# Reworked start of the value projection, early weight sums for group 3, and a new order of the Vector engine's accumulations around the second stage of the down projection

A Trainium2 kernel in raw Bass, reviewed for correctness before it was run.

## The reference

~~~python
import jax, jax.numpy as jnp
from jax import lax
import numpy as np
D_MODEL = 1024
BATCH = 1
SEQ = 1024
DEPTH = 1
HGRN_HEADS = 4
HGRN_DK = 128
HGRN_DV = 128
HGRN_WIDTH = HGRN_HEADS * HGRN_DK
CHUNK = 64
ATTN_HEADS = 8
ATTN_KV_HEADS = 2
ATTN_GROUP = ATTN_HEADS // ATTN_KV_HEADS
ATTN_HD = 64
ATTN_WIDTH = ATTN_HEADS * ATTN_HD
KV_WIDTH = ATTN_KV_HEADS * ATTN_HD
WINDOW = 128
BLOCK = 128
MIX_WIDTH = HGRN_HEADS * HGRN_DV + ATTN_WIDTH
PROJ_WIDTH = 4 * HGRN_WIDTH + ATTN_WIDTH + 2 * KV_WIDTH
SPLITS = [HGRN_WIDTH, 2 * HGRN_WIDTH, 3 * HGRN_WIDTH, 4 * HGRN_WIDTH,
          4 * HGRN_WIDTH + ATTN_WIDTH, 4 * HGRN_WIDTH + ATTN_WIDTH + KV_WIDTH]
D_FF = -(-8 * D_MODEL // (3 * 256)) * 256
EPS = 1e-6
NEG_INF = -1e30
kernel_name = "hymba_hgrn2_swa_sink_block"
def rms_norm(x, gain):
    xf = x.astype(jnp.float32)
    y = xf * lax.rsqrt(jnp.mean(xf * xf, axis=-1, keepdims=True) + EPS)
    return (y * gain.astype(jnp.float32)).astype(x.dtype)
def hgrn2_mixer(q, f_logit, i, g, lb, out_gain):
    B, S, _ = q.shape
    f32 = jnp.float32
    lb = lb.astype(f32)
    q = jax.nn.silu(q.astype(f32)) * (HGRN_DK ** -0.5)
    f = lb + (1.0 - lb) * jax.nn.sigmoid(f_logit.astype(f32))
    k = 1.0 - f
    logf = jnp.log(f)
    v = i.astype(f32)
    nc = S // CHUNK
    def to_chunks(t, d):
        return t.reshape(B, nc, CHUNK, HGRN_HEADS, d).transpose(1, 0, 3, 2, 4)
    xs = (to_chunks(q, HGRN_DK), to_chunks(k, HGRN_DK), to_chunks(v, HGRN_DV), to_chunks(logf, HGRN_DK))
    causal = jnp.tril(jnp.ones((CHUNK, CHUNK), dtype=bool))[:, :, None]
    def step(state, inp):
        qb, kb, vb, gb = inp
        bcum = jnp.cumsum(gb, axis=2)
        diff = bcum[:, :, :, None, :] - bcum[:, :, None, :, :]
        decay = jnp.exp(jnp.where(causal, diff, NEG_INF))
        scores = jnp.einsum('bhtc,bhsc,bhtsc->bhts', qb, kb, decay)
        o_intra = jnp.einsum('bhts,bhsv->bhtv', scores, vb)
        o_inter = jnp.einsum('bhtc,bhcv->bhtv', qb * jnp.exp(bcum), state)
        btot = bcum[:, :, -1:, :]
        k_dec = kb * jnp.exp(btot - bcum)
        new_state = jnp.exp(btot[:, :, 0, :])[..., None] * state + jnp.einsum('bhsc,bhsv->bhcv', k_dec, vb)
        return new_state, o_intra + o_inter
    s0 = jnp.zeros((B, HGRN_HEADS, HGRN_DK, HGRN_DV), f32)
    _, o = lax.scan(step, s0, xs)
    o = o.transpose(1, 0, 3, 2, 4).reshape(B, S, HGRN_HEADS, HGRN_DV)
    o = rms_norm(o, out_gain).reshape(B, S, HGRN_HEADS * HGRN_DV)
    return o * jax.nn.silu(g.astype(f32))
def swa_sink_mixer(q, k, v, q_gain, k_gain, sinks):
    B, S, _ = q.shape
    f32 = jnp.float32
    q = rms_norm(q.astype(f32).reshape(B, S, ATTN_KV_HEADS, ATTN_GROUP, ATTN_HD), q_gain) * (ATTN_HD ** -0.5)
    k = rms_norm(k.astype(f32).reshape(B, S, ATTN_KV_HEADS, ATTN_HD), k_gain)
    v = v.astype(f32).reshape(B, S, ATTN_KV_HEADS, ATTN_HD)
    nb = S // BLOCK
    def band(t):
        prev = jnp.pad(t, ((0, 0), (BLOCK, 0), (0, 0), (0, 0)))[:, :S]
        cur_b = t.reshape(B, nb, BLOCK, ATTN_KV_HEADS, ATTN_HD)
        prev_b = prev.reshape(B, nb, BLOCK, ATTN_KV_HEADS, ATTN_HD)
        return jnp.concatenate([prev_b, cur_b], axis=2)
    kb, vb = band(k), band(v)
    qb = q.reshape(B, nb, BLOCK, ATTN_KV_HEADS, ATTN_GROUP, ATTN_HD)
    scores = jnp.einsum('bnqhgd,bnkhd->bnhgqk', qb, kb)
    n_idx = jnp.arange(nb)[:, None, None]
    qpos = n_idx * BLOCK + jnp.arange(BLOCK)[None, :, None]
    kpos = n_idx * BLOCK - BLOCK + jnp.arange(2 * BLOCK)[None, None, :]
    rel = qpos - kpos
    mask = (rel >= 0) & (rel < WINDOW) & (kpos >= 0)
    scores = jnp.where(mask[None, :, None, None], scores, NEG_INF)
    s = sinks.astype(f32).reshape(ATTN_KV_HEADS, ATTN_GROUP)[None, None, :, :, None, None]
    m = jnp.maximum(jnp.max(scores, axis=-1, keepdims=True), s)
    p = jnp.exp(scores - m)
    denom = jnp.sum(p, axis=-1, keepdims=True) + jnp.exp(s - m)
    out = jnp.einsum('bnhgqk,bnkhd->bnqhgd', p / denom, vb)
    return out.reshape(B, S, ATTN_WIDTH)
def setup_inputs(seed: int = 0) -> dict:
    key = jax.random.key(seed)
    ks = jax.random.split(key, 14)
    f32 = jnp.float32
    nrm = lambda k, shape, scale: jax.random.normal(k, shape, f32) * scale
    return {
        "x": jax.random.normal(ks[0], (BATCH, SEQ, D_MODEL), f32),
        "norm1_gain": 1.0 + nrm(ks[1], (DEPTH, D_MODEL), 0.02),
        "w_in": nrm(ks[2], (DEPTH, D_MODEL, PROJ_WIDTH), D_MODEL ** -0.5),
        "hgrn_lb_logits": nrm(ks[3], (DEPTH + 1, HGRN_WIDTH), 0.5),
        "hgrn_out_gain": 1.0 + nrm(ks[4], (DEPTH, HGRN_DV), 0.02),
        "q_norm_gain": 1.0 + nrm(ks[5], (DEPTH, ATTN_HD), 0.02),
        "k_norm_gain": 1.0 + nrm(ks[6], (DEPTH, ATTN_HD), 0.02),
        "attn_sinks": nrm(ks[7], (DEPTH, ATTN_HEADS), 0.5),
        "w_out": nrm(ks[8], (DEPTH, MIX_WIDTH, D_MODEL), MIX_WIDTH ** -0.5),
        "norm2_gain": 1.0 + nrm(ks[9], (DEPTH, D_MODEL), 0.02),
        "w_ffn_gate": nrm(ks[10], (DEPTH, D_MODEL, D_FF), D_MODEL ** -0.5),
        "w_ffn_up": nrm(ks[11], (DEPTH, D_MODEL, D_FF), D_MODEL ** -0.5),
        "w_ffn_down": nrm(ks[12], (DEPTH, D_FF, D_MODEL), D_FF ** -0.5),
    }
def reference(x, norm1_gain, w_in, hgrn_lb_logits, hgrn_out_gain, q_norm_gain, k_norm_gain,
              attn_sinks, w_out, norm2_gain, w_ffn_gate, w_ffn_up, w_ffn_down):
    h = x
    lb_all = jnp.cumsum(jax.nn.softmax(hgrn_lb_logits.astype(jnp.float32), axis=0), axis=0)
    for l in range(DEPTH):
        u = rms_norm(h, norm1_gain[l])
        proj = u @ w_in[l]
        hq, hf, hi, hg, aq, ak, av = jnp.split(proj, SPLITS, axis=-1)
        o_rec = hgrn2_mixer(hq, hf, hi, hg, lb_all[l], hgrn_out_gain[l])
        o_att = swa_sink_mixer(aq, ak, av, q_norm_gain[l], k_norm_gain[l], attn_sinks[l])
        mixed = jnp.concatenate([o_rec, o_att], axis=-1).astype(h.dtype)
        h = h + mixed @ w_out[l]
        u = rms_norm(h, norm2_gain[l])
        h = h + (jax.nn.silu(u @ w_ffn_gate[l]) * (u @ w_ffn_up[l])) @ w_ffn_down[l]
    return h
_drawn_inputs = setup_inputs
def setup_inputs(seed=0):
    import zlib
    import numpy as np
    out = dict(_drawn_inputs(seed))
    spreads = {}
    factors = {'norm1_gain': 4.031,
     'hgrn_out_gain': 6.507,
     'q_norm_gain': 8.0,
     'k_norm_gain': 8.0,
     'attn_sinks': 64.0,
     'norm2_gain': 12.306}
    for name, (base, spread) in spreads.items():
        noise = np.random.default_rng([zlib.crc32(name.encode()), seed]).standard_normal(out[name].shape)
        drawn = base * np.exp(spread * noise) if base else spread * noise
        out[name] = __import__('jax').numpy.asarray(drawn.astype(out[name].dtype))
    for name, factor in factors.items():
        out[name] = (out[name] * factor).astype(out[name].dtype)
    return out
~~~

## The kernel before

This version passed the check below.

Parts that the change does not touch are left out, as marked.

~~~python
from contextlib import ExitStack
import concourse.bass as bass
from concourse import mybir
ALU = mybir.AluOpType
ACT = mybir.ActivationFunctionType
AX = mybir.AxisListType
F32 = mybir.dt.float32
F32R = mybir.dt.float32r
BF16 = mybir.dt.bfloat16
I8 = mybir.dt.int8
P = 128
D = 1024
T = 1024
KT = D // P
HALF = 512
NH = 4
NC = T // P
HD = 64
AH, KVH = 8, 2
GRP = AH // KVH
VW = (NH * P + KVH * HD) // 2
F = 2816
FT = F // P
EPS = 1e-6
TINY = 1e-18
NEG = -1e30
LEVELS = 6
TILE = 32
BASE = 4
SHORT = 4
SPREAD = 7
KB = 1024
N_PROJ = 5 + 3 * NH
N_UNITS = N_PROJ + 9
V_FIRST = 7
RS_AFTER = 9
W_GAP = 3
LAG = 3
VISIT_PARTS = (1, 2, 2, 2, 2, 2, 1, 1, 2, 2)
N_SC = 4
H0_EXTRA = 8
OC_EXTRA = 4
OUT_EARLY = 16
TAIL = 2
TILES = (0, 1, 4, 5, 2, 3, 6, 7)
# ... lines 46 to 179 left out
def build(nc, xT, wv, wproj, wo_a, wo_b, wo_c, wg, wu, wd, gain1, gain2, lbl, ogain, qgain, kgain, sinks, yT):
    ctx = ExitStack()
    with ctx:
# ... lines 183 to 185 left out
        def sem(name):
            return ctx.enter_context(nc.semaphore(name))
# ... lines 188 to 197 left out
        S = at("S", 5.5, [P, 2, P])
# ... lines 199 to 242 left out
        K = at("K", 147, [P, T])
        Q = at("Q", 151, [P, T])
        B = at("B", 155, [P, T])
        DD = [at("D0", 159, [P, T]), at("D1", 163, [P, T])]
        M = [at("M0", 167, [P, T]), at("M1", 171, [P, T])]
        A = at("A", 175, [P, T])
        X0 = at("X0", 179, [P, T])
        KDT = at("KDT", 183, [P, NC, P])
# ... lines 251 to 312 left out
        PIECE = ((0, 2), (2, 4), (4, 6), (6, 7))
# ... lines 314 to 323 left out
        hD = nc.dram_tensor("h_kept", (2, KT, P, HALF), F32, kind="Internal").ap()
        hidD = nc.dram_tensor("hidden", (FT // 2, P, 7, HALF), F32, kind="Internal").ap()
        ps = ctx.enter_context(nc.psum_tensor("ps", [P, 8, HALF], F32))
# ... lines 327 to 392 left out
        N_CONST = 6
        NSUM = (((0, 1), (2, 3), (0, 2), (4, 5), (6, 7), (4, 6), (0, 4)), tuple((0, m) for m in range(1, KT)))
# ... lines 395 to 407 left out
        GROUPS = FT
        LAST = GROUPS - 1
        STAGES = FT // 2 + 1
        N = 2 * STAGES
# ... lines 412 to 416 left out
        done = {pg: i + 1 for i, pg in enumerate(products)}
        def banks(g):
            return ((3, 4, 5, 6), (0, 1, 2, 7))[g % 2]
        def up_buffer(g):
            return (1, g // 2) if g % 2 == 0 else (0, (g + 1) // 2)
        def stage_pairs(s):
            return [j for j in (s - 1, s) if 0 <= j < STAGES - 1]
        def a_base(s):
            return 4 * s - 2 if s else 0
        ddone, dadded = {}, {}
        for n in range(N):
            last = n == N - 1
            for p, i in [(1, n), (5, n), (4, n - 1), (6, n)] + [(p, n) for p in ((2, 7, 3, 4) if last else (2, 3, 7))]:
                if i >= 0:
                    ddone[p, i] = len(ddone) + 1
            for what, i in ([("C22", n - 1)] + [(e, n) for e in (("E12", "E22") if n >= N - 4 else ("E",))]
                            + [("C21", n - 1)] + [(c, n) for c in (("C11", "C22", "C12", "C21") if last else ("C11", "C12"))]):
                if i >= 0 and (what, i) not in dadded:
                    dadded[what, i] = len(dadded) + 1
        block = ctx.enter_context(nc.Block())
        @block.sync
        def _(sp):
            xv = xT.rearrange("(k p) t -> k p t", p=P)
            sp.dma_start(x[:, 0, 0:HALF], xv[0, :, 0:HALF]).then_inc(s_g1, 16)
            sp.dma_start(x[:, 0, HALF:T], xv[0, :, HALF:T]).then_inc(s_x[0], 16)
            sp.dma_start(x[:, 1, 0:HALF], xv[1, :, 0:HALF]).then_inc(s_x1a, 16)
            sp.dma_start(x[:, 1, HALF:T], xv[1, :, HALF:T]).then_inc(s_x[1], 16)
            for k in range(2, KT):
                sp.dma_start(vraw[:, k * VW:(k + 1) * VW], wv[0, :, k * VW:(k + 1) * VW]).then_inc(s_vraw[k], 16)
                sp.dma_start(x[:, k, :], xv[k, :, :]).then_inc(s_x[k], 16)
            for dst, src in ((g2, gain2), (lb_in, lbl), (og, ogain), (sink, sinks), (qg, qgain), (kg, kgain)):
                sp.dma_start(dst, src).then_inc(s_const, 16)
            for step in order:
                if step[0] == "W":
                    u = step[1]
                    if u >= 2:
                        sp.wait_ge(s_wlo, u - 1)
# ... lines 454 to 462 left out
                if step == ("W", 1):
                    for i in range(KT):
                        sp.wait_ge(s_vlo, i + 1)
                        sp.dma_start(vraw[:, i * VW:(i + 1) * VW], wv[1, :, i * VW:(i + 1) * VW])\
                            .then_inc(s_vraw[i], 16)
# ... lines 468 to 472 left out
                if step[0] == "XW":
                    sp.wait_ge(s_omm, 16)
                    sp.dma_start(g0raw[:, :], wg[0, :, :]).then_inc(s_w0[0], 16)
                    sp.dma_start(u0raw[:, :], wu[0, :, :]).then_inc(s_w0[1], 16)
                if step[0] == "XU":
                    sp.wait_ge(s_kq, 8)
                    sp.dma_start(uraw[0][:, :], wu[1, :, :]).then_inc(s_uraw[0], 16)
                if step[0] == "XG":
                    sp.wait_ge(s_oc, 32)
                    sp.dma_start(graw[1][:, :], wg[1, :, :]).then_inc(s_graw[1], 16)
            sp.wait_ge(s_on, 3)
            sp.dma_start(graw[0][:, :], wg[2, :, :]).then_inc(s_graw[0], 16)
            for x2 in range(2):
                for m in range(KT):
                    sp.wait_ge(s_oadd, o_no[32 - 8 * x2 + m] + 1)
                    sp.dma_start(hD[x2, m, :, :], h[:, x2, m, :]).then_inc(s_hst[x2], 16)
            sp.wait_ge(s_t2, 2)
            sp.dma_start(uraw[1][:, :], wu[2, :, :]).then_inc(s_uraw[1], 16)
            sp.dma_start(graw2[:, :], wg[2, :, :]).then_inc(s_graw2, 16)
            def unit_in(j, i):
                a, b = PIECE[i]
                sp.dma_start(ubraw[j % 3][i][:, :, :], hidD[j, :, a:b, :]).then_inc(s_ub[j % 3][i], 16)
            def weights_in(s, a, b):
                for i, j in enumerate(stage_pairs(s)):
                    sp.dma_start(araw[s % 2][i][:, a:b, :], wd[j, :, s % 2, a:b, :])\
                        .then_inc((s_a3 if a == 0 else s_a1)[s % 2], 16)
            def residual_in(q):
                for t in range(4):
                    m = 4 * (q // 2) + q % 2 + 2 * (t // 2)
                    sp.dma_start(yacc[q][:, t, :], hD[t % 2, m, :, :]).then_inc(s_yin[q], 16)
            for g in range(1, GROUPS):
                if g + 2 < GROUPS:
                    b, n = up_buffer(g + 2)
                    sp.wait_ge(s_sum, 4 * g)
                    sp.wait_ge(s_22lo, g)
                    sp.dma_start(uraw[b][:, :], wu[g + 2, :, :]).then_inc(s_uraw[b], 16)
                if g % 2 == 0:
                    j = g // 2 - 1
                    sp.wait_ge(s_tsum, 4 * j + 4)
                    sp.dma_start(hidD[j, :, :, :], hst[:, 0:7, :]).then_inc(s_hidout, 16)
                if g + 2 < GROUPS:
                    sp.wait_ge(s_prod, done[2, g])
                    sp.dma_start(graw[g % 2][:, :], wg[g + 2, :, :]).then_inc(s_graw[g % 2], 16)
                if g == LAST - 2:
                    weights_in(0, 0, 3)
                    weights_in(0, 3, 4)
                if g == LAST - 1:
                    sp.wait_ge(s_prod, done[2, g])
                    weights_in(1, 0, 3)
                    weights_in(1, 3, 4)
            sp.wait_ge(s_hidout, 16 * 3)
            sp.wait_ge(s_prod, done[1, LAST])
            for i in range(4):
                unit_in(0, i)
            sp.wait_ge(s_hst[0], 16 * KT)
            sp.wait_ge(s_hst[1], 16 * KT)
            sp.wait_ge(s_prod, done[6, LAST])
            residual_in(0)
            residual_in(1)
            sp.wait_ge(s_prod, done[2, LAST])
            for i in range(4):
                unit_in(1, i)
            sp.wait_ge(s_prod, done[7, LAST])
            residual_in(2)
            sp.wait_ge(s_prod, done[4, LAST])
            residual_in(3)
            for i in range(4):
                unit_in(2, i)
            sp.wait_ge(s_tsum, 4 * (GROUPS // 2))
            sp.dma_start(hidD[GROUPS // 2 - 1, :, :, :], hst[:, 0:7, :]).then_inc(s_hidout, 16)
            for s in range(2, STAGES):
                n = 2 * s - 3
                unit = 3 <= s < STAGES - 1
                if unit:
                    if s == STAGES - 2:
                        sp.wait_ge(s_hidout, 16 * (GROUPS // 2))
                    sp.wait_ge(s_dprod, ddone[5, n])
                    unit_in(s, 0)
# ... lines 551 to 561 left out
            for n in range(N - 4, N):
                q, m = n % 4, 4 * (n % 4 // 2) + n % 2
                if n < N - 1:
                    sp.wait_ge(s_dadd, dadded["C12", n])
                    sp.dma_start(yv[m, :, :].rearrange("p (x t) -> p x t", x=2), yacc[q][:, 0:2, :]).then_inc(s_out, 16)
                    sp.wait_ge(s_dadd, dadded["C21", n])
                    sp.dma_start(yv[m + 2, :, :].rearrange("p (x t) -> p x t", x=2), yacc[q][:, 2:4, :])\
                        .then_inc(s_out, 16)
                else:
                    for t, what in ((0, "C11"), (3, "C22"), (1, "C12"), (2, "C21")):
                        sp.wait_ge(s_dadd, dadded[what, n])
                        sp.dma_start(yv[m + 2 * (t // 2), :, (t % 2) * HALF:(t % 2 + 1) * HALF], yacc[q][:, t, :])\
                            .then_inc(s_out, 16)
            sp.wait_ge(s_out, 16 * 10)
        @block.gpsimd
        def _(pool):
            def weight_sums(g):
                b, n_in = up_buffer(g)
                gw, uw, sw = graw[g % 2], uraw[b], s12[g % 2]
                pool.wait_ge(s_uraw[b], 16 * n_in)
                pool.wait_ge(s_graw[g % 2], 16 * ((g + 1) // 2))
                if g == 1:
                    pool.wait_ge(s_on, NH - 1 + 2)
                else:
                    pool.wait_ge(s_prod, done[6, g - 2])
                n = 4 * (g - 1)
                if g == 3:
                    pool.wait_ge(s_sum, n)
                nc.gpsimd.tensor_tensor(sw[:, 0:HALF], uw[:, 0:HALF], uw[:, HALF:D], ALU.add).then_inc(s_sum, 1)
                pool.wait_ge(s_sum, n + 1)
                nc.gpsimd.tensor_tensor(sw[:, HALF:D], sw[:, 0:HALF], gw[:, 0:HALF], ALU.subtract).then_inc(s_sum, 1)
                if g > 1:
                    pool.wait_ge(s_34lo, g - 1)
                nc.gpsimd.tensor_tensor(s34[:, 0:HALF], gw[:, 0:HALF], uw[:, 0:HALF], ALU.subtract).then_inc(s_sum, 1)
                pool.wait_ge(s_sum, n + 2)
                nc.gpsimd.tensor_tensor(s34[:, HALF:D], gw[:, HALF:D], sw[:, HALF:D], ALU.subtract).then_inc(s_sum, 1)
            n0 = [0]
            def step0(ins):
                n0[0] += 1
# ... lines 601 to 627 left out
            for lv in range(1, SHORT):
                L = 2 << lv
# ... lines 630 to 713 left out
            def down_sums(s):
# ... lines 715 to 718 left out
                elif s == 1:
                    pool.wait_ge(s_22lo, LAST)
                    pool.wait_ge(s_prod, done[6, LAST - 1])
                else:
                    pool.wait_ge(s_prod, done[1, 3])
                pool.wait_ge(s_a3[b], 16 + loads)
                for i in range(len(prs)):
# ... lines 726 to 739 left out
                pool.wait_ge(s_asum, n)
                for i in range(len(prs)):
                    r, m = araw[b][i], asum[b][i]
                    nc.gpsimd.tensor_tensor(m[:, 2, :], r[:, 2, :], m[:, 1, :], ALU.subtract).then_inc(s_asum, 1)
            def fold_p5(q):
                n = N - 8 + q
                pool.wait_ge(s_dadd, dadded["C22", n])
                nc.gpsimd.tensor_tensor(yacc[q][:, 1, :], yacc[q][:, 1, :], p5acc[q][:, :], ALU.add).then_inc(s_fold, 1)
                nc.gpsimd.tensor_tensor(yacc[q][:, 3, :], yacc[q][:, 3, :], p5acc[q][:, :], ALU.add).then_inc(s_fold, 1)
            pool.wait_ge(s_olo, 20)
            hidden_sums(0)
            hidden_2(1)
            weight_sums(3)
            hidden_sums(1)
            for g in range(2, GROUPS):
                if 3 <= g < LAST:
                    weight_sums(g + 1)
                if g == LAST - 1:
                    down_sums(0)
                if g == LAST:
                    down_sums(1)
                hidden_2(g)
                hidden_sums(g)
            for s in range(2, STAGES):
                down_sums(s)
                if s >= STAGES - 2:
                    fold_p5(2 * (s - STAGES + 2))
                    fold_p5(2 * (s - STAGES + 2) + 1)
        @block.scalar
        def _(act):
            nc.scalar.dma_start(g1, gain1).then_inc(s_g1, 16)
            nc.scalar.dma_start(vraw[:, 0:VW], wv[0, :, 0:VW]).then_inc(s_vraw[0], 16)
            nc.scalar.dma_start(vraw[:, VW:2 * VW], wv[0, :, VW:2 * VW]).then_inc(s_vraw[1], 16)
            nc.scalar.preload_act_table_set("natural_log_exp_and_others")
            def square(k):
                if k >= 4:
                    act.wait_ge(s_acc, k - 3)
                nc.scalar.activation(sq[:, 1 + k % 3 if k else 0, :], x[:, k, :], ACT.Square).then_inc(s_sq, 1)
            for k in range(KT):
                if k == 0:
                    act.wait_ge(s_g1, 32)
                    nc.scalar.activation(uhi[:, k, 0:HALF], x[:, k, 0:HALF], ACT.Copy, scale=g1[:, k:k + 1])\
                        .then_inc(s_uhi, 1)
                act.wait_ge(s_vraw[k], 16)
                nc.scalar.activation(vhi[0][:, k * VW:(k + 1) * VW], vraw[:, k * VW:(k + 1) * VW], ACT.Copy)\
                    .then_inc(s_vhi, 1)
                if k < 2:
                    if k:
                        act.wait_ge(s_x1a, 16)
                        nc.scalar.activation(uhi[:, k, 0:HALF], x[:, k, 0:HALF], ACT.Copy, scale=g1[:, k:k + 1])\
                            .then_inc(s_uhi, 1)
                    act.wait_ge(s_x[k], 16)
                    nc.scalar.activation(uhi[:, k, HALF:T], x[:, k, HALF:T], ACT.Copy, scale=g1[:, k:k + 1])\
                        .then_inc(s_uhi, 1)
                else:
                    act.wait_ge(s_x[k], 16)
                    nc.scalar.activation(uhi[:, k, :], x[:, k, :], ACT.Copy, scale=g1[:, k:k + 1]).then_inc(s_uhi, 1)
                    square(k - 2)
            square(KT - 2)
            square(KT - 1)
            for i in range(KT):
                act.wait_ge(s_vraw[i], 32)
                nc.scalar.activation(vhi[1][:, i * VW:(i + 1) * VW], vraw[:, i * VW:(i + 1) * VW], ACT.Copy)\
                    .then_inc(s_vhi, 1)
            act.wait_ge(s_pool0, 2)
            act.wait_ge(s_rt, 1)
            nc.scalar.activation(rtok, ps[:, 6, VW:VW + NC], ACT.Ln, scale=1.0 / D, bias=eps).then_inc(s_rtok, 1)
            act.wait_ge(s_rtok, 1)
            nc.scalar.activation(rtok, rtok, ACT.Exp, scale=-0.5).then_inc(s_rtok, 1)
            act.wait_ge(s_rtok, 2)
            def value_out(g):
                n, t = g // NC, g % NC
                act.wait_ge(s_vmm, g + 1)
                nc.scalar.activation(v[:, t, n * VW:(n + 1) * VW], ps[:, g % 8, 0:VW], ACT.Copy,
                                     scale=rtok[:, t:t + 1]).then_inc(s_vev, 1)
            def gate_hi(g):
                act.wait_ge(s_graw[g % 2], 16 * ((g + 1) // 2))
                nc.scalar.activation(ghi[g % 2][:, :], graw[g % 2][:, :], ACT.Copy).then_inc(s_ghi, 1)
            def s12_hi(g):
                act.wait_ge(s_sum, 4 * g - 2)
                nc.scalar.activation(s12hi[g % 2][:, :], s12[g % 2][:, :], ACT.Copy).then_inc(s_12hi, 1)
            def s34_hi(g):
                act.wait_ge(s_sum, 4 * g)
                if g > 1:
                    act.wait_ge(s_prod, done[7, g - 1])
                nc.scalar.activation(s34hi[:, :], s34[:, :], ACT.Copy).then_inc(s_34hi, 1)
            def a22_hi(g):
                b, n = up_buffer(g)
                act.wait_ge(s_uraw[b], 16 * n)
                if g > 1:
                    act.wait_ge(s_prod, done[4, g - 1])
                nc.scalar.activation(ahi[:, :], uraw[b][:, HALF:D], ACT.Copy).then_inc(s_22hi, 1)
            def norm_rstd(x):
                act.wait_ge(s_nss, x + 1)
# ... lines 834 to 840 left out
            for step in order:
# ... lines 842 to 944 left out
                elif kind == "LV":
                    _, hh, lv = step
                    L = 2 << lv
# ... lines 948 to 1083 left out
            def unit_hi(j, i):
# ... lines 1085 to 1089 left out
                if j == 2 and i == 2:
                    act.wait_ge(s_hid1, GROUPS)
                    act.wait_ge(s_hid2, GROUPS)
                nc.scalar.activation(ubhi[j % 3][i][:, :, :], ubraw[j % 3][i][:, :, :], ACT.Copy).then_inc(s_ubhi, 1)
            def weight_hi(s, i):
                b, n = s % 2, len(stage_pairs(s))
                act.wait_ge(s_asum, 2 * a_base(s) + 2 * n)
                if s == 1:
                    act.wait_ge(s_prod, done[(2, 7)[i], LAST])
                if s == 2 and i == 1:
                    act.wait_ge(s_hidout, 16 * (GROUPS // 2))
                if s == 0:
                    act.wait_ge(s_sum, 4 * (GROUPS - 2))
                    act.wait_ge(s_22lo, GROUPS - 2)
                    act.wait_ge(s_prod, done[2, LAST - 1])
                nc.scalar.activation(arhi[b][i][:, :, :], araw[b][i][:, :, :], ACT.Copy).then_inc(s_ahi, 1)
            def sums_hi(s, i):
# ... lines 1107 to 1109 left out
            def down_seed_b(n):
                a, b, c, e = banks(n)
                act.wait_ge(s_dprod, ddone[1, n])
                if n >= 2:
                    act.wait_ge(s_dadd, dadded["C21", n - 2])
                else:
                    act.wait_ge(s_hid1, LAST + n)
                nc.scalar.activation(ps[:, b, :], ps[:, a, :], ACT.Copy).then_inc(s_dseedb, 1)
            def down_seed_c(n):
                a, b, c, e = banks(n)
                act.wait_ge(s_dprod, ddone[6, n])
                if n >= 2:
                    act.wait_ge(s_dadd, dadded["C12", n - 2])
                else:
                    act.wait_ge(s_c12, LAST - 1 + n)
# ... lines 1125 to 1151 left out
                    act.wait_ge(s_first, 4)
                operand_hi(6, 2 * c, 2 * c + 2, t3[:, 2 * c:2 * c + 2, :])
            seed_c(1)
            for c in range(2):
                act.wait_ge(s_t4, c + 1)
                operand_hi(3, 2 * c, 2 * c + 2, h[:, 0, 4 + 2 * c:6 + 2 * c, :])
            seed_b(2)
            s12_hi(2)
            silu_1(1)
            s34_hi(2)
            silu_2(1)
            keep_p5(2)
            seed_c(2)
            gate_hi(3)
            a22_hi(2)
            s12_hi(3)
            silu_1(2)
            silu_2(2)
            for g in range(3, GROUPS):
                s34_hi(g)
                seed_b(g)
                a22_hi(g)
                keep_p5(g)
                if g < LAST:
                    gate_hi(g + 1)
                seed_c(g)
# ... lines 1178 to 1222 left out
                    down_seed_c(2 * s + 1)
        @block.tensor
        def _(pe):
            def three(out, whi_, wlo_, xhi_, xlo_, first, last, seeded=False):
                nc.tensor.matmul(out, whi_, xhi_, start=first, stop=False, skip_group_check=seeded)
                nc.tensor.matmul(out, whi_, xlo_, start=False, stop=False, skip_group_check=seeded)
                return nc.tensor.matmul(out, wlo_, xhi_, start=False, stop=last, skip_group_check=seeded)
            def value_part(g, k):
                n, t = g // NC, g % NC
                tok, w = slice(t * P, (t + 1) * P), slice(k * VW, (k + 1) * VW)
                return three(ps[:, g % 8, 0:VW], uhi[:, k, tok], ulo[:, k, tok], vhi[n][:, w], vlo[n][:, w],
                             k == 0, k == KT - 1)
            def norm_sum(x):
                if x == 0:
                    pe.wait_ge(s_st, NH * NC)
                pe.wait_ge(s_nacc, 7 * (x + 1))
                nc.tensor.matmul(ps[:, 4 + x, :], ones[:, :], nsq[x][0][:, :], start=True, stop=True).then_inc(s_nss, 1)
            def first_group(half, k):
                a, b, c, e = banks(0)
                t = k if half else TILES[k]
                w = slice(t * P, (t + 1) * P)
                if half == 0:
                    pe.wait_ge(s_olo, k + 1)
                    hi, lo = operand(t // 4, t % 4)
                elif k < 4:
                    pe.wait_ge(s_b12lo, k + 1)
                    hi, lo = b12hi[:, k, :], b12lo[:, k, :]
                else:
                    pe.wait_ge(s_olo, 8 + k - 3)
                    hi, lo = ohi[2][:, k - 4, :], olo[2][:, k - 4, :]
                mg = three(ps[:, (a, c)[half], :], g0hi[:, w], g0lo[:, w], hi, lo, k == 0, k == KT - 1)
                mu = three(ps[:, (b, e)[half], :], u0hi[:, w], u0lo[:, w], hi, lo, k == 0, k == KT - 1)
                if k == KT - 1:
                    mg.then_inc(s_first, 1)
                    mu.then_inc(s_first, 1)
            pe.wait_ge(s_pool0, 1)
            for _ in range(11):
                nc.tensor.matmul(ps[:, 7, 0:P], ones[:, :], ones[:, :], start=True, stop=True)
            pe.wait_ge(s_pool0, 2)
            for k in range(KT):
                pe.wait_ge(s_vlo, k + 1)
                if k >= 2:
                    pe.wait_ge(s_ulo, k + 3)
                for g in range(V_FIRST):
                    if k < 2 and g % 4 == 0:
                        pe.wait_ge(s_ulo, 2 * k + g // 4 + 1)
                    mm = value_part(g, k)
                    if k == KT - 1:
                        mm.then_inc(s_vmm, 1)
            pe.wait_ge(s_acc, KT - 1)
            for t in range(NC):
                mm = nc.tensor.matmul(ps[:, 6, VW + t:VW + t + 1], sqsum[:, t * P:(t + 1) * P], ones[:, 0:1],
                                      start=True, stop=True)
            mm.then_inc(s_rt, 1)
            for step in order:
                kind = step[0]
                if kind == "V":
                    _, n, t = step
# ... lines 1281 to 1285 left out
                    for k in range(KT):
                        if g == NC:
                            pe.wait_ge(s_vlo, KT + k + 1)
                        mm = value_part(g, k)
                    mm.then_inc(s_vmm, 1)
# ... lines 1291 to 1317 left out
                elif kind == "O":
# ... lines 1319 to 1332 left out
                    for k in range(2 * part, min(2 * part + 2, n_k)):
                        t = slice(half * HALF, (half + 1) * HALF)
                        if grp == 2 or k == 3 and grp == 1:
                            if g % 8 == 0:
                                pe.wait_ge(s_mlo, 7 + half + 1)
                                pe.wait_ge(s_wlo, N_PROJ + 9)
                            w = slice(m * P, (m + 1) * P)
# ... lines 1340 to 1526 left out
            def down_product(p, n):
# ... lines 1528 to 1534 left out
                if p == 1:
                    pe.wait_ge(s_alo, a_base(s) + len(prs) + (s == 1))
                    if n >= 2:
                        pe.wait_ge(s_dadd, dadded["C11", n - 2])
                    else:
                        pe.wait_ge(s_sg1, LAST + n)
                elif p == 5:
                    if n >= 2:
                        pe.wait_ge(s_dadd, dadded["E", n - 2] if n < N - 2 else dadded["E22", n - 2])
                    else:
                        pe.wait_ge(s_p5s, LAST - 1 + n)
                elif p == 6:
                    pe.wait_ge(s_alo, a_base(s) + 2 * len(prs))
                    pe.wait_ge(s_dseedb, n + 1)
                elif p == 2:
# ... lines 1550 to 1552 left out
                elif p == 4:
                    pe.wait_ge(s_dadd, dadded["C22", n])
                pe.wait_ge(s_ublo, 4 * max(prs) + piece + 1)
                w = slice(q * P, (q + 1) * P)
# ... lines 1557 to 1581 left out
                else:
                    down_product(7, n)
                    down_product(3, n)
                    down_product(4, n)
        @block.vector
        def _(dve):
            def gate_lo(g):
                dve.wait_ge(s_ghi, g)
                if g != 2:
                    dve.wait_ge(s_sum, 4 * g)
                nc.vector.tensor_tensor(glo[g % 2][:, :], graw[g % 2][:, :], ghi[g % 2][:, :].bitcast(F32),
                                        ALU.subtract).then_inc(s_glo, 1)
            def sums_2():
                gw, uw, sw = graw2, uraw[1], s12[0]
                dve.wait_ge(s_uraw[1], 16)
                nc.vector.tensor_tensor(sw[:, 0:HALF], uw[:, 0:HALF], uw[:, HALF:D], ALU.add).then_inc(s_sum, 1)
                dve.wait_ge(s_graw2, 16)
                dve.wait_ge(s_sum, 5)
                nc.vector.tensor_tensor(sw[:, HALF:D], sw[:, 0:HALF], gw[:, 0:HALF], ALU.subtract).then_inc(s_sum, 1)
                nc.vector.tensor_tensor(s34[:, 0:HALF], gw[:, 0:HALF], uw[:, 0:HALF], ALU.subtract).then_inc(s_sum, 1)
                dve.wait_ge(s_sum, 6)
                nc.vector.tensor_tensor(s34[:, HALF:D], gw[:, HALF:D], sw[:, HALF:D], ALU.subtract).then_inc(s_sum, 1)
            def s12_lo(g):
                dve.wait_ge(s_12hi, g)
                dve.wait_ge(s_sum, 4 * g)
                nc.vector.tensor_tensor(s12lo[g % 2][:, :], s12[g % 2][:, :], s12hi[g % 2][:, :].bitcast(F32),
                                        ALU.subtract).then_inc(s_12lo, 1)
            def s34_lo(g):
                dve.wait_ge(s_34hi, g)
                nc.vector.tensor_tensor(s34lo[:, :], s34[:, :], s34hi[:, :].bitcast(F32), ALU.subtract)\
                    .then_inc(s_34lo, 1)
            def a22_lo(g):
                dve.wait_ge(s_22hi, g)
                nc.vector.tensor_tensor(alo[:, :], uraw[up_buffer(g)[0]][:, HALF:D], ahi[:, :].bitcast(F32),
                                        ALU.subtract).then_inc(s_22lo, 1)
            def value_weights_lo(n, i):
                c = slice(i * VW, (i + 1) * VW)
                dve.wait_ge(s_vhi, KT * n + i + 1)
                nc.vector.tensor_tensor(vlo[n][:, c], vraw[:, c], vhi[n][:, c].bitcast(F32), ALU.subtract)\
                    .then_inc(s_vlo, 1)
            def norm_tile(x, k):
                dve.wait_ge(s_nrs, x + 1)
# ... lines 1624 to 1636 left out
            for k in range(KT):
                if k:
                    value_weights_lo(0, k)
                for i, cols in enumerate((slice(0, HALF), slice(HALF, T)) if k < 2 else (slice(0, T),)):
                    dve.wait_ge(s_uhi, 2 * k + i + 1 if k < 2 else k + 3)
                    nc.vector.scalar_tensor_tensor(ulo[:, k, cols], x[:, k, cols], g1[:, k:k + 1],
                                                   uhi[:, k, cols].bitcast(F32), ALU.mult, ALU.subtract).then_inc(s_ulo, 1)
                    if k == 0 and i == 0:
                        value_weights_lo(0, 0)
# ... lines 1646 to 1657 left out
            for step in order:
# ... lines 1659 to 1791 left out
                elif kind == "LV" and step[2]:
                    _, hh, lv = step
                    L = 2 << lv
# ... lines 1795 to 1807 left out
                elif kind == "LX":
                    _, hh, lv = step
                    L = 2 << lv
# ... lines 1811 to 1932 left out
            def weight_lo(s, i):
# ... lines 1934 to 1936 left out
                nc.vector.tensor_tensor(arlo[b][i][:, :, :], araw[b][i][:, :, :], arhi[b][i][:, :, :].bitcast(F32),
                                        ALU.subtract).then_inc(s_alo, 1)
            def sums_lo(s, i):
                b, n = s % 2, len(stage_pairs(s))
                dve.wait_ge(s_ahi, a_base(s) + n + i + 1 - (s == 1 and i == 0))
                nc.vector.tensor_tensor(aslo[b][i][:, :, :], asum[b][i][:, :, :], ashi[b][i][:, :, :].bitcast(F32),
                                        ALU.subtract).then_inc(s_alo, 1)
            def down_add(what, n):
                q = n % 4
                t = {"C11": 0, "C12": 1, "C21": 2, "C22": 3, "E12": 1, "E22": 3}[what]
# ... lines 1947 to 1951 left out
                elif what == "C12" and n >= N - 4:
                    dve.wait_ge(s_dadd, dadded["E12", n])
                elif what == "C22" and n >= N - 4:
                    dve.wait_ge(s_dadd, dadded["E22", n])
                elif n >= N - 4 and what in ("E12", "E22"):
                    dve.wait_ge(s_fold, 2 * q + 2)
                else:
                    dve.wait_ge(s_dadd, dadded[what, n - 4])
                nc.vector.tensor_tensor(yacc[q][:, t, :], ps[:, bank, :], yacc[q][:, t, :], ALU.add).then_inc(s_dadd, 1)
            def keep_e(n):
                q, e = n % 4, banks(n)[3]
                dve.wait_ge(s_dprod, ddone[5, n])
                if n < 4:
                    nc.vector.tensor_copy(p5acc[q][:, :], ps[:, e, :]).then_inc(s_dadd, 1)
                else:
                    dve.wait_ge(s_dadd, dadded["E", n - 4])
                    nc.vector.tensor_tensor(p5acc[q][:, :], ps[:, e, :], p5acc[q][:, :], ALU.add).then_inc(s_dadd, 1)
            norm_tile(1, 0)
# ... lines 1970 to 1996 left out
                operand_lo(5, 2 * c, 2 * c + 2, t2[:, 2 * c:2 * c + 2, :], 15 + c)
            s34_lo(1)
            for c in range(2):
                operand_lo(6, 2 * c, 2 * c + 2, t3[:, 2 * c:2 * c + 2, :], 17 + c)
            for c in range(2):
                kk = slice(2 * c, 2 * c + 2)
                dve.wait_ge(s_t2, c + 1)
                dve.wait_ge(s_olo, 8)
                nc.vector.tensor_tensor(h[:, 0, 4 + 2 * c:6 + 2 * c, :], h[:, 0, 4 + 2 * c:6 + 2 * c, :], t2[:, kk, :],
                                        ALU.subtract).then_inc(s_t4, 1)
            hid_1(0)
            hid_2_first()
            sums_2()
            s12_lo(2)
            gate_2(1)
            up_2(1)
            a22_lo(1)
            operand_lo(3, 0, 2, h[:, 0, 4:6, :], 19)
            operand_lo(3, 2, 4, h[:, 0, 6:8, :], 20)
            s34_lo(2)
            hid_1(1)
            a22_lo(2)
            gate_lo(3)
            gate_2(2)
            up_2(2)
            s12_lo(3)
            for g in range(3, GROUPS):
                s34_lo(g)
                hid_1(g - 1)
                a22_lo(g)
                if g < LAST:
                    gate_lo(g + 1)
                    s12_lo(g + 1)
                else:
                    for i in range(4):
# ... lines 2032 to 2045 left out
            unit_lo(1, 0)
            keep_e(1)
            sums_lo(1, 1)
            down_add("C21", 0)
            unit_lo(1, 1)
            down_add("C11", 1)
            down_add("C12", 1)
            for s in range(1, STAGES):
                n = 2 * s
                n_next = len(stage_pairs(s + 1)) if s + 1 < STAGES else 0
                unit = s + 1 < STAGES - 1
                final = s >= STAGES - 2
                down_add("C22", n - 1)
                if s == 1:
                    unit_lo(1, 2)
                    unit_lo(1, 3)
                elif len(stage_pairs(s)) > 1:
                    sums_lo(s, 1)
                if unit:
                    unit_lo(s + 1, 0)
                if final:
                    down_add("E12", n)
                    down_add("E22", n)
                else:
                    keep_e(n)
                if unit:
                    unit_lo(s + 1, 1)
                down_add("C21", n - 1)
                if unit:
                    unit_lo(s + 1, 2)
                down_add("C11", n)
                if unit:
                    unit_lo(s + 1, 3)
                down_add("C12", n)
                down_add("C22", n)
                if n_next:
                    weight_lo(s + 1, 0)
                if final:
                    down_add("E12", n + 1)
                    down_add("E22", n + 1)
                else:
                    keep_e(n + 1)
                if n_next > 1:
                    weight_lo(s + 1, 1)
                down_add("C21", n)
                if n_next:
                    sums_lo(s + 1, 0)
                down_add("C11", n + 1)
                if s + 1 < STAGES:
                    down_add("C12", n + 1)
# ... lines 2096 to 2098 left out
def kernel(x, norm1_gain, w_in, hgrn_lb_logits, hgrn_out_gain, q_norm_gain, k_norm_gain, attn_sinks, w_out,
# ... lines 2100 to 2102 left out
    from concourse.bass_utils import run_bass_kernel_spmd
    def tiles(w):
        k, n = w.shape
        return w.reshape(k // P, P, n // P, P).transpose(2, 1, 0, 3).reshape(n // P, P, k)
# ... lines 2107 to 2147 left out
    args = [nc.dram_tensor(n, a.shape, mybir.dt.from_np(a.dtype), kind="ExternalInput").ap()
            for n, a in arrays.items()]
    y = nc.dram_tensor("yT", (D, T), F32, kind="ExternalOutput").ap()
# ... lines 2151 to 2154 left out
~~~

## The change

The change removes waits at three places. The first value matmuls run row by row as soon as the high parts of `uhi` and `vhi` exist, with `g1` loaded from the sync queue. The weight sums of group 3 move from GpSimd to the Vector engine, and `wg[3]` is fetched as soon as product 2 of group 1 is done. In the down projection, the Vector engine prepares all stage-2 weight residues early and takes `C21`, `C22`, `C11`, `C12` and `E` around column 3 in a new order. The `dadded` table is extended to describe that order.

~~~diff
--- before.py
+++ after.py
@@ -425,8 +425,11 @@
             return 4 * s - 2 if s else 0
         ddone, dadded = {}, {}
         for n in range(N):
             last = n == N - 1
+            if n == 3:
+                for what, i in (("C21", 2), ("C22", 3), ("C11", 3), ("C12", 3), ("E", 3)):
+                    dadded[what, i] = len(dadded) + 1
             for p, i in [(1, n), (5, n), (4, n - 1), (6, n)] + [(p, n) for p in ((2, 7, 3, 4) if last else (2, 3, 7))]:
                 if i >= 0:
                     ddone[p, i] = len(ddone) + 1
             for what, i in ([("C22", n - 1)] + [(e, n) for e in (("E12", "E22") if n >= N - 4 else ("E",))]
@@ -437,8 +440,9 @@
         @block.sync
         def _(sp):
             xv = xT.rearrange("(k p) t -> k p t", p=P)
             sp.dma_start(x[:, 0, 0:HALF], xv[0, :, 0:HALF]).then_inc(s_g1, 16)
+            sp.dma_start(g1, gain1).then_inc(s_g1, 16)
             sp.dma_start(x[:, 0, HALF:T], xv[0, :, HALF:T]).then_inc(s_x[0], 16)
             sp.dma_start(x[:, 1, 0:HALF], xv[1, :, 0:HALF]).then_inc(s_x1a, 16)
             sp.dma_start(x[:, 1, HALF:T], xv[1, :, HALF:T]).then_inc(s_x[1], 16)
             for k in range(2, KT):
@@ -499,8 +503,10 @@
             def residual_in(q):
                 for t in range(4):
                     m = 4 * (q // 2) + q % 2 + 2 * (t // 2)
                     sp.dma_start(yacc[q][:, t, :], hD[t % 2, m, :, :]).then_inc(s_yin[q], 16)
+            sp.wait_ge(s_prod, done[2, 1])
+            sp.dma_start(graw[1][:, :], wg[3, :, :]).then_inc(s_graw[1], 16)
             for g in range(1, GROUPS):
                 if g + 2 < GROUPS:
                     b, n = up_buffer(g + 2)
                     sp.wait_ge(s_sum, 4 * g)
@@ -509,9 +515,9 @@
                 if g % 2 == 0:
                     j = g // 2 - 1
                     sp.wait_ge(s_tsum, 4 * j + 4)
                     sp.dma_start(hidD[j, :, :, :], hst[:, 0:7, :]).then_inc(s_hidout, 16)
-                if g + 2 < GROUPS:
+                if 1 < g < GROUPS - 2:
                     sp.wait_ge(s_prod, done[2, g])
                     sp.dma_start(graw[g % 2][:, :], wg[g + 2, :, :]).then_inc(s_graw[g % 2], 16)
                 if g == LAST - 2:
                     weights_in(0, 0, 3)
@@ -584,9 +590,9 @@
                     pool.wait_ge(s_on, NH - 1 + 2)
                 else:
                     pool.wait_ge(s_prod, done[6, g - 2])
                 n = 4 * (g - 1)
-                if g == 3:
+                if g == 4:
                     pool.wait_ge(s_sum, n)
                 nc.gpsimd.tensor_tensor(sw[:, 0:HALF], uw[:, 0:HALF], uw[:, HALF:D], ALU.add).then_inc(s_sum, 1)
                 pool.wait_ge(s_sum, n + 1)
                 nc.gpsimd.tensor_tensor(sw[:, HALF:D], sw[:, 0:HALF], gw[:, 0:HALF], ALU.subtract).then_inc(s_sum, 1)
@@ -748,9 +754,8 @@
                 nc.gpsimd.tensor_tensor(yacc[q][:, 3, :], yacc[q][:, 3, :], p5acc[q][:, :], ALU.add).then_inc(s_fold, 1)
             pool.wait_ge(s_olo, 20)
             hidden_sums(0)
             hidden_2(1)
-            weight_sums(3)
             hidden_sums(1)
             for g in range(2, GROUPS):
                 if 3 <= g < LAST:
                     weight_sums(g + 1)
@@ -766,9 +771,8 @@
                     fold_p5(2 * (s - STAGES + 2))
                     fold_p5(2 * (s - STAGES + 2) + 1)
         @block.scalar
         def _(act):
-            nc.scalar.dma_start(g1, gain1).then_inc(s_g1, 16)
             nc.scalar.dma_start(vraw[:, 0:VW], wv[0, :, 0:VW]).then_inc(s_vraw[0], 16)
             nc.scalar.dma_start(vraw[:, VW:2 * VW], wv[0, :, VW:2 * VW]).then_inc(s_vraw[1], 16)
             nc.scalar.preload_act_table_set("natural_log_exp_and_others")
             def square(k):
@@ -1160,10 +1164,10 @@
             silu_1(1)
             s34_hi(2)
             silu_2(1)
             keep_p5(2)
+            gate_hi(3)
             seed_c(2)
-            gate_hi(3)
             a22_hi(2)
             s12_hi(3)
             silu_1(2)
             silu_2(2)
@@ -1231,8 +1235,18 @@
                 n, t = g // NC, g % NC
                 tok, w = slice(t * P, (t + 1) * P), slice(k * VW, (k + 1) * VW)
                 return three(ps[:, g % 8, 0:VW], uhi[:, k, tok], ulo[:, k, tok], vhi[n][:, w], vlo[n][:, w],
                              k == 0, k == KT - 1)
+            def value_row(k, tiles):
+                w = slice(k * VW, (k + 1) * VW)
+                for t in tiles:
+                    nc.tensor.matmul(ps[:, t, 0:VW], uhi[:, k, t * P:(t + 1) * P], vhi[0][:, w], start=k == 0, stop=False)
+                pe.wait_ge(s_vlo, k + 1)
+                for t in tiles:
+                    nc.tensor.matmul(ps[:, t, 0:VW], uhi[:, k, t * P:(t + 1) * P], vlo[0][:, w], start=False, stop=False)
+                pe.wait_ge(s_ulo, 2 * k + 1 + (tiles[0] > 0))
+                for t in tiles:
+                    nc.tensor.matmul(ps[:, t, 0:VW], ulo[:, k, t * P:(t + 1) * P], vhi[0][:, w], start=False, stop=False)
             def norm_sum(x):
                 if x == 0:
                     pe.wait_ge(s_st, NH * NC)
                 pe.wait_ge(s_nacc, 7 * (x + 1))
@@ -1258,15 +1272,17 @@
             pe.wait_ge(s_pool0, 1)
             for _ in range(11):
                 nc.tensor.matmul(ps[:, 7, 0:P], ones[:, :], ones[:, :], start=True, stop=True)
             pe.wait_ge(s_pool0, 2)
-            for k in range(KT):
+            for k in range(2):
+                for half in range(2):
+                    pe.wait_ge(s_vhi, k + 1)
+                    pe.wait_ge(s_uhi, 2 * k + half + 1)
+                    value_row(k, range(4 * half, min(4 * half + 4, V_FIRST)))
+            for k in range(2, KT):
                 pe.wait_ge(s_vlo, k + 1)
-                if k >= 2:
-                    pe.wait_ge(s_ulo, k + 3)
+                pe.wait_ge(s_ulo, k + 3)
                 for g in range(V_FIRST):
-                    if k < 2 and g % 4 == 0:
-                        pe.wait_ge(s_ulo, 2 * k + g // 4 + 1)
                     mm = value_part(g, k)
                     if k == KT - 1:
                         mm.then_inc(s_vmm, 1)
             pe.wait_ge(s_acc, KT - 1)
@@ -1590,17 +1606,23 @@
                 if g != 2:
                     dve.wait_ge(s_sum, 4 * g)
                 nc.vector.tensor_tensor(glo[g % 2][:, :], graw[g % 2][:, :], ghi[g % 2][:, :].bitcast(F32),
                                         ALU.subtract).then_inc(s_glo, 1)
-            def sums_2():
-                gw, uw, sw = graw2, uraw[1], s12[0]
-                dve.wait_ge(s_uraw[1], 16)
+            def early_sums(g):
+                b, n_in = up_buffer(g)
+                gw, uw, sw, n = (graw2 if g == 2 else graw[1]), uraw[b], s12[g % 2], 4 * (g - 1)
+                dve.wait_ge(s_uraw[b], 16 * n_in)
+                if g == 3:
+                    dve.wait_ge(s_prod, done[6, 1])
                 nc.vector.tensor_tensor(sw[:, 0:HALF], uw[:, 0:HALF], uw[:, HALF:D], ALU.add).then_inc(s_sum, 1)
-                dve.wait_ge(s_graw2, 16)
-                dve.wait_ge(s_sum, 5)
+                if g == 2:
+                    dve.wait_ge(s_graw2, 16)
+                else:
+                    dve.wait_ge(s_graw[1], 32)
+                dve.wait_ge(s_sum, n + 1)
                 nc.vector.tensor_tensor(sw[:, HALF:D], sw[:, 0:HALF], gw[:, 0:HALF], ALU.subtract).then_inc(s_sum, 1)
                 nc.vector.tensor_tensor(s34[:, 0:HALF], gw[:, 0:HALF], uw[:, 0:HALF], ALU.subtract).then_inc(s_sum, 1)
-                dve.wait_ge(s_sum, 6)
+                dve.wait_ge(s_sum, n + 2)
                 nc.vector.tensor_tensor(s34[:, HALF:D], gw[:, HALF:D], sw[:, HALF:D], ALU.subtract).then_inc(s_sum, 1)
             def s12_lo(g):
                 dve.wait_ge(s_12hi, g)
                 dve.wait_ge(s_sum, 4 * g)
@@ -2005,19 +2027,20 @@
                 nc.vector.tensor_tensor(h[:, 0, 4 + 2 * c:6 + 2 * c, :], h[:, 0, 4 + 2 * c:6 + 2 * c, :], t2[:, kk, :],
                                         ALU.subtract).then_inc(s_t4, 1)
             hid_1(0)
             hid_2_first()
-            sums_2()
+            early_sums(2)
             s12_lo(2)
             gate_2(1)
             up_2(1)
             a22_lo(1)
             operand_lo(3, 0, 2, h[:, 0, 4:6, :], 19)
             operand_lo(3, 2, 4, h[:, 0, 6:8, :], 20)
             s34_lo(2)
+            early_sums(3)
+            gate_lo(3)
             hid_1(1)
             a22_lo(2)
-            gate_lo(3)
             gate_2(2)
             up_2(2)
             s12_lo(3)
             for g in range(3, GROUPS):
@@ -2054,13 +2077,14 @@
                 n = 2 * s
                 n_next = len(stage_pairs(s + 1)) if s + 1 < STAGES else 0
                 unit = s + 1 < STAGES - 1
                 final = s >= STAGES - 2
-                down_add("C22", n - 1)
+                if s != 2:
+                    down_add("C22", n - 1)
                 if s == 1:
                     unit_lo(1, 2)
                     unit_lo(1, 3)
-                elif len(stage_pairs(s)) > 1:
+                elif s > 2 and len(stage_pairs(s)) > 1:
                     sums_lo(s, 1)
                 if unit:
                     unit_lo(s + 1, 0)
                 if final:
@@ -2079,8 +2103,18 @@
                 down_add("C12", n)
                 down_add("C22", n)
                 if n_next:
                     weight_lo(s + 1, 0)
+                if s == 1:
+                    weight_lo(2, 1)
+                    down_add("C21", n)
+                    down_add("C22", n + 1)
+                    sums_lo(2, 0)
+                    down_add("C11", n + 1)
+                    down_add("C12", n + 1)
+                    sums_lo(2, 1)
+                    keep_e(n + 1)
+                    continue
                 if final:
                     down_add("E12", n + 1)
                     down_add("E22", n + 1)
                 else:
~~~

## The check

The check is the build for the chip, then a run in the instruction-level simulator with its race detector on. The run must end, and the outputs must be finite and agree with the reference within bounds. The ways it can end:

A. it passes
B. a data race: two accesses to the same memory (SBUF, PSUM or DRAM) that nothing orders, a PSUM bank conflict among them
C. a semaphore race: a wait that different increments can meet, or an increment or clear that is not ordered with a wait and can change what the wait sees
D. deadlock or hang: instructions wait on each other for ever, whether the build finds the cycle, the simulator stops, or the run times out
E. NaN or inf turns up in an output or on the way
F. wrong values: finite, but they differ from the reference by more than the check allows
G. a read of memory that was never written or still holds another tile's data, or an access out of bounds
H. the build refuses the kernel: no space, an operand or instruction that the hardware rules do not allow, or a check of the builder such as low-precision accumulation
I. the chip stops the program with an error

## The review, before the run

**Down projection, `s_dadd` (least trusted).** Every wait on `s_dadd` uses `dadded`, so the table must number the adds in the order in which the Vector engine issues them.

Table, counted by hand:
- n=0: E0=1, C11=2, C12=3.
- n=1: C22(0)=4, E1=5, C21(0)=6, C11=7, C12=8.
- n=2: C22(1)=9, E2=10, C21(1)=11, C11=12, C12=13.
- n=3: the new block runs first and gives C21(2)=14, C22(3)=15, C11(3)=16, C12(3)=17, E3=18.
- The ordinary list for n=3 then begins with `("C22", n - 1)`. C22(2) is not yet in the table, so it becomes 19.

Vector code for s=1, n=2:
- C22(1) is the 9th add, E2 the 10th, C21(1) the 11th, C11(2) the 12th and C12(2) the 13th.
- The unconditional `down_add("C22", n)` is C22(2), the 14th.
- The new branch then issues C21(2) as 15th, C22(3) 16th, C11(3) 17th, C12(3) 18th and E3 19th.

So C22(2) is issued 14th but listed as 19. The other five are each listed one too low. From E4=20 onward the two agree again.

TensorE waits `elif p == 4: pe.wait_ge(s_dadd, dadded["C22", n])`. For n=2 that asks for 19. When the Vector engine has finished C22(2), `s_dadd` is 14. Its next add is C21(2), which reads the bank that product 4 of column 2 completes. The wait inside `down_add` is in the omitted lines, but C21 can only follow `ddone[4, 2]`.

TensorE therefore waits for 19 before product (4,2), and the Vector engine waits for (4,2) before the 15th increment. Only `down_add` and `keep_e` on the Vector engine raise `s_dadd`, so nothing else can break the cycle. The too-low entries, such as C21(2)=14 used by `down_seed_b(4)`, would be early waits, but that point is never reached.

**Vector residues for stage 2.** `s_alo` still rises in the order weight 0, weight 1, sums 0, sums 1. Skipping `sums_lo(s, 1)` and `C22` at s=2 matches the early issue. Safe.

**Value rows.** `s_uhi` is 1 and 2 for the halves of k=0, then 3 and 4 for k=1, matching `2 * k + half + 1`. `s_ulo` matches `2 * k + 1 + (tiles[0] > 0)`. Only the first matmul per bank at k=0 has `start`, each tile owns one bank (0 to 6), and `stop` comes at k=7. Safe.

**`g1`.** Two DMAs add 16 each to `s_g1`, and ScalarE waits for the full 32. Safe.

**`graw[1]` early load.** `done[2, 1]` covers the old readers. `gate_lo(1)` waits `s_sum` 4 before making the low part that product 2 consumes, so the group 1 sums and residue have been read. The count reaches 32, as both `gate_hi(3)` and `early_sums(3)` expect. Safe.

**`early_sums(3)`.**
- `up_buffer(3)` is (0, 2), so the wait is for 32. The sync queue issues that load after `s_sum` 4 and `s_22lo` 1, and `a22_lo(1)` precedes this point.
- `s12[1]` is guarded by `done[6, 1]`.
- `s34` was last read by `s34_lo(2)`, earlier on the same engine and covered by the wait for `s_sum` 9 ahead of the write, and that op waited for `s34_hi(2)`.
- Increments 9 to 12 come from the Vector engine, and GpSimd starts group 4 only after `s_sum` 12. Safe.

**`gate_hi(3)` before `seed_c(2)`.** Its load needs only `done[2, 1]`, so the new order adds no visible cycle. `gate_lo(3)` gets `s_sum` 12 from its own engine and `s_ghi` 3 from ScalarE.

**Numerics and space.** There are no new buffers, dtypes or operand shapes. Regrouping the value products changes only the order between banks; within each bank the fp32 order of summation stays the same.

Chances: A 3%, B 2%, C 1%, D 91%, E 0.5%, F 1%, G 0.5%, H 0.5%, I 0.5%.

Forecast: D.

## The result

The version deadlocked.

~~~text
DeadlockException: Deadlock detected!
simulate(): machine quiescent with 5 timeline(s) still parked — deadlock:
  core 0 I-11315: parked on SemWait { wait: SyncWait { sync_type: semaphore, id: 250, ant_name: Some("down_product"), wait_mode: sem_ge_imm, wait_value: Some(23), wait_reg: None }, receive_overhead_ns: 11 }
  core 0 I-1313: parked on SemWait { wait: SyncWait { sync_type: semaphore, id: 250, ant_name: Some("down_product"), wait_mode: sem_ge_imm, wait_value: Some(27), wait_reg: None }, receive_overhead_ns: 8 }
  core 0 I-2803: parked on SemWait { wait: SyncWait { sync_type: semaphore, id: 250, ant_name: Some("down_product"), wait_mode: sem_ge_imm, wait_value: Some(24), wait_reg: None }, receive_overhead_ns: 4 }
  core 0 I-593: parked on SemWait { wait: SyncWait { sync_type: semaphore, id: 250, ant_name: Some("down_product"), wait_mode: sem_ge_imm, wait_value: Some(25), wait_reg: None }, receive_overhead_ns: 0 }
  core 0 I-8479: parked on SemWait { wait: SyncWait { sync_type: semaphore, id: 253, ant_name: Some("down_added"), wait_mode: sem_ge_imm, wait_value: Some(19), wait_reg: None }, receive_overhead_ns: 12 }
  Core 0: PE waits for DVE, DVE waits for PE.
  Core 0: PE is stuck at I-8479 (EventSemaphore, just before kernel.py:1231): down_added (Sem253) is 14 and must be >= 19. DVE I-11316 (TensorTensor, kernel.py:1982) would add 1, but comes 1 instruction after I-11315, where DVE is stuck; 109 more instructions would add to it.
  Core 0: DVE is stuck at I-11315 (EventSemaphore, just before kernel.py:1982): down_product (Sem250) is 22 and must be >= 23. PE I-8485 (Matmult, kernel.py:1233) would add 1, but comes 6 instructions after I-8479, where PE is stuck; 145 more instructions would add to it.
  Core 0: SP is stuck at I-593 (DMACopy, kernel.py:501): down_product (Sem250) is 22 and must be >= 25. PE I-8485 (Matmult, kernel.py:1233) would add 1, but comes 6 instructions after I-8479, where PE is stuck; 145 more instructions would add to it.
  Core 0: ACT is stuck at I-2803 (EventSemaphore, just before kernel.py:1129): down_product (Sem250) is 22 and must be >= 24. PE I-8485 (Matmult, kernel.py:1233) would add 1, but comes 6 instructions after I-8479, where PE is stuck; 145 more instructions would add to it.
  Core 0: PL is stuck at I-1313 (EventSemaphore, just before kernel.py:733): down_product (Sem250) is 22 and must be >= 27. PE I-8485 (Matmult, kernel.py:1233) would add 1, but comes 6 instructions after I-8479, where PE is stuck; 145 more instructions would add to it.
~~~

## The repair

A later version passed the same check. Against the failing version:

~~~diff
--- before.py
+++ after.py
@@ -421,19 +421,19 @@
             return (1, g // 2) if g % 2 == 0 else (0, (g + 1) // 2)
         def stage_pairs(s):
             return [j for j in (s - 1, s) if 0 <= j < STAGES - 1]
         def a_base(s):
             return 4 * s - 2 if s else 0
         ddone, dadded = {}, {}
         for n in range(N):
             last = n == N - 1
             if n == 3:
-                for what, i in (("C21", 2), ("C22", 3), ("C11", 3), ("C12", 3), ("E", 3)):
+                for what, i in (("C22", 2), ("C21", 2), ("C22", 3), ("C11", 3), ("C12", 3), ("E", 3)):
                     dadded[what, i] = len(dadded) + 1
             for p, i in [(1, n), (5, n), (4, n - 1), (6, n)] + [(p, n) for p in ((2, 7, 3, 4) if last else (2, 3, 7))]:
                 if i >= 0:
                     ddone[p, i] = len(ddone) + 1
             for what, i in ([("C22", n - 1)] + [(e, n) for e in (("E12", "E22") if n >= N - 4 else ("E",))]
                             + [("C21", n - 1)] + [(c, n) for c in (("C11", "C22", "C12", "C21") if last else ("C11", "C12"))]):
                 if i >= 0 and (what, i) not in dadded:
                     dadded[what, i] = len(dadded) + 1
         block = ctx.enter_context(nc.Block())
~~~

## Why

**The fault.** Every printed wait on `s_dadd` takes its value from `dadded`, so that table must number the adds in the order in which the Vector engine issues them. The change gave column 3 a table of its own: `if n == 3: for what, i in (("C21", 2), ("C22", 3), ("C11", 3), ("C12", 3), ("E", 3))`. That list leaves out `("C22", 2)`, which the Vector engine issues before all five.

The table up to `C12` of column 2 holds 13 entries. The new block then gives C21(2)=14, C22(3)=15, C11(3)=16, C12(3)=17 and E(3)=18. The ordinary list for n=3 runs next and starts with `("C22", n - 1)`. C22(2) is not yet in the table, so it gets 19.

The Vector code at s=1, n=2 issues C12(2) as the 13th add. The unchanged `down_add("C22", n)` follows as the 14th. The new branch then issues C21(2), C22(3), C11(3), C12(3) and E(3) as 15th to 19th.

**The order of events.** By `ddone`, columns 0, 1 and 2 take 6, 7 and 7 increments of `s_dprod`. In column 3, product 1 is the 21st, product 5 the 22nd and product (4, 2) the 23rd.

- On TensorE, `elif p == 4: pe.wait_ge(s_dadd, dadded["C22", n])` stands before product (4, 2) and asks for 19.
- On the Vector engine, C22(2) stands first and raises `s_dadd` to 14. C21(2) is the next add and waits for `s_dprod` 23. The 19th add comes after it.

TensorE therefore waits for an add that stands behind C21(2), and C21(2) waits for the product that stands behind TensorE's wait. The add that TensorE really needed, C22(2), has already been done.

The tool shows these numbers: "down_added (Sem253) is 14 and must be >= 19", and "down_product (Sem250) is 22 and must be >= 23". Its totals agree as well. The code makes 124 adds, which is 14 + 1 + 109, and 168 products, which is 22 + 1 + 145.

SP, ACT and PL wait for 25, 24 and 27 on the same product counter. They are held up by TensorE and are not part of the cycle.

**The repair.** One tuple gains `("C22", 2)` at its front. The table then reads C22(2)=14, C21(2)=15, C22(3)=16, C11(3)=17, C12(3)=18, E(3)=19, which is exactly the issue order. The ordinary lists skip names already present, and E(4) is 20 before and after the repair.

This is a cure. TensorE now waits for the very add it needs, and no wait was dropped. The same line also corrects the other five entries, each of which was one too low.

Nothing else differs from the failing version. The value rows, the moved `g1` load, `early_sums` and the early `graw[1]` load all stayed in the version that passed, so they have no part in the failure.

**Not settled.** The low entries, such as C21(2)=14 in the wait of `down_seed_b(4)`, would have let a reader of the count go one add early. Whether that would have become a data race was not run, because the machine stops before that point.

## On a chip

The fault would hang a chip too: the two waits are plain semaphore waits in the program, and neither counter can rise without the other engine. This rests on the code and on the Trainium skill's "Debugging Trainium Hangs", which lists an unsatisfiable set of semaphore waits as a cause of kernel hangs; no chip run is shown.

## The review in hindsight

The review named the fault and the right letter. The deciding step was to write out two numberings side by side, the table's and the Vector engine's: "So C22(2) is issued 14th but listed as 19." It then placed that value in the TensorE wait before product 4, and found that the next add needs the product behind that wait. The run gave the same 14 and 19.

One link was inferred rather than read. The wait in `down_add` for C21 lies in omitted lines, and the review said that C21 "can only follow `ddone[4, 2]`". The tool's 23 is `ddone[4, 2]`, so the inference held. The review could have given that number, since the `ddone` loop is printed in full.

The parts it called safe are all kept in the version that passed.

## What to carry to other kernels

When wait values come from a table that mirrors another engine's issue order, write both sequences out with numbers after any reordering and compare them entry by entry. In a special case placed ahead of a general loop, look for the item that the general loop would have numbered first: if it is left out, it slides behind the whole block. An entry that is too high makes a waiter ask for a later event and can close a cycle, while entries that are too low let waits pass early, so check both directions.
